# A change to a kernel

A Trainium2 kernel in Tile. Each change is traced through the code before it is run; then its result is given, and at the end why.

## The inputs

From the reference program:

~~~python
D_MODEL = 1024
BATCH = 1
SEQ = 256
DEPTH = 1
HEAD_DIM = 64
N_HEADS_MOBA = 8
N_HEADS_SB = 8
D_MOBA = N_HEADS_MOBA * HEAD_DIM
D_SB = N_HEADS_SB * HEAD_DIM
MOBA_BLOCK = 256
MOBA_TOP_K = 3
Q_CHUNK = 128
ROPE_THETA = 500000.0
ROPE_DIM = HEAD_DIM // 4
D_FF = 2816
FFN_RES = 0.5
EPS = 1e-6
D_IN = 3 * D_MOBA + 3 * D_SB + 2 * D_MODEL
NEG = -1e30
kernel_name = "hybrid_moba_stickbreaking_macaron"
_drawn_inputs = setup_inputs
def setup_inputs(seed: int = 0) -> dict:
    key = jax.random.key(seed)
    ks = jax.random.split(key, 18)
    def w(k, shape, fan_in):
        return jax.random.normal(k, shape, jnp.float32) * fan_in ** -0.5
    def gain(k):
        return 1.0 + 0.05 * jax.random.normal(k, (DEPTH, D_MODEL), jnp.float32)
    return {
        "x": jax.random.normal(ks[0], (BATCH, SEQ, D_MODEL), jnp.float32),
        "positions": jnp.broadcast_to(jnp.arange(SEQ, dtype=jnp.int32), (BATCH, SEQ)),
        "ffn1_norm": gain(ks[1]),
        "ffn1_w_gate": w(ks[2], (DEPTH, D_MODEL, D_FF), D_MODEL),
        "ffn1_w_up": w(ks[3], (DEPTH, D_MODEL, D_FF), D_MODEL),
        "ffn1_w_down": w(ks[4], (DEPTH, D_FF, D_MODEL), D_FF),
        "mix_norm": gain(ks[5]),
        "w_in": w(ks[6], (DEPTH, D_MODEL, D_IN), D_MODEL),
        "b_gate": 0.02 * jax.random.normal(ks[7], (DEPTH, 2 * D_MODEL), jnp.float32),
        "w_branch_moba": w(ks[8], (DEPTH, D_MOBA, D_MODEL), D_MOBA),
        "w_branch_sb": w(ks[9], (DEPTH, D_SB, D_MODEL), D_SB),
        "w_out": w(ks[10], (DEPTH, D_MODEL, D_MODEL), D_MODEL),
        "ffn2_norm": gain(ks[11]),
        "ffn2_w_gate": w(ks[12], (DEPTH, D_MODEL, D_FF), D_MODEL),
        "ffn2_w_up": w(ks[13], (DEPTH, D_MODEL, D_FF), D_MODEL),
        "ffn2_w_down": w(ks[14], (DEPTH, D_FF, D_MODEL), D_FF),
        "final_norm": 1.0 + 0.05 * jax.random.normal(ks[15], (D_MODEL,), jnp.float32),
    }
def setup_inputs(seed=0):
    import zlib
    import numpy as np
    out = dict(_drawn_inputs(seed))
    spreads = {}
    factors = {'b_gate': 8.0, 'ffn2_norm': 3.029}
    for name, (base, spread) in spreads.items():
        noise = np.random.default_rng([zlib.crc32(name.encode()), seed]).standard_normal(out[name].shape)
        drawn = base * np.exp(spread * noise) if base else spread * noise
        out[name] = __import__('jax').numpy.asarray(drawn.astype(out[name].dtype))
    for name, factor in factors.items():
        out[name] = (out[name] * factor).astype(out[name].dtype)
    return out
~~~

## The kernel

This version passes the check below.

~~~python
from contextlib import ExitStack
import concourse.bass as bass
import concourse.tile as tile
from concourse import mybir
from concourse.masks import make_identity
from concourse._compat import with_exitstack
F32 = mybir.dt.float32
F32R = mybir.dt.float32r
BF16 = mybir.dt.bfloat16
I32 = mybir.dt.int32
AF = mybir.ActivationFunctionType
ALU = mybir.AluOpType
AX = mybir.AxisListType
PSUM = bass.MemoryType.PSUM
P = 128
T = 256
D = 1024
FF = 2816
KD = D // P
FB = FF // 256
KF = FF // P
HD = 64
NH = 8
EPS = 1e-6
NEG = -1e30
CH = 2
N_TILES = 376
W_IN = FB * KD + 2 * KF
W_BR = W_IN + 10 * KD
W_OUT = W_BR + 16
W_FFN2 = W_OUT + 2 * KD
TAIL = 4
WB = 10
AHEAD = 7
INV_FREQ = [
    float.fromhex(s)
    for s in (
        "0x1.0p+0", "0x1.8d275ep-3", "0x1.34119p-5", "0x1.ddee9cp-8",
        "0x1.72ba44p-10", "0x1.1f91fp-12", "0x1.be2188p-15", "0x1.5a0f4ep-17",
    )
]
def _inv_two_pi_pieces(n):
    from fractions import Fraction
    rest = 1 / Fraction(
        "6.283185307179586476925286766559005768394338798750211641949889184615632812572417997256"
    )
    out = []
    for _ in range(n):
        e = 0
        while rest * Fraction(2) ** e < 2048:
            e += 1
        piece = Fraction(int(rest * Fraction(2) ** e)) / Fraction(2) ** e
        out.append(float(piece))
        rest -= piece
    return out
TURNS = _inv_two_pi_pieces(5)
TWO_PI = 6.2831850
class Weave:
    def __init__(self):
        self.now = 0
        self.tasks = []
    def add(self, gen, delay=0, long=False):
        self.tasks.append([self.now + delay, gen, long])
    def _step(self, task):
        try:
            d = next(task[1])
        except StopIteration:
            self.tasks.remove(task)
            return True
        task[0] = self.now + max(d, 1)
        return d > 0
    def tick(self):
        self.now += 1
        for task in sorted(self.tasks, key=lambda task: task[2]):
            if task[0] <= self.now and self._step(task):
                return
    def flush(self, long=False):
        while any(long or not task[2] for task in self.tasks):
            self.now += 1
            for task in list(self.tasks):
                if long or not task[2]:
                    self._step(task)
class Weights:
    def __init__(self, nc, pool, stream, gain, bufs, ahead):
        self.nc, self.pool, self.stream, self.gain = nc, pool, stream, gain
        self.bufs, self.ahead = bufs, ahead
        self.loaded = self.ready = self.freed = self.at = 0
        self.raw, self.parts = {}, {}
    def load(self, n):
        while self.loaded < min(n, N_TILES // CH):
            c = self.loaded
            raw = self.pool.tile([P, CH * 512], F32, name=f"raw{c}", tag="raw", bufs=3)
            for j in range(CH if c < 4 else 1):
                s = slice(j * 512, (j + 1) * 512) if c < 4 else slice(0, CH * 512)
                self.nc.sync.dma_start(raw[:, s], self.stream[c, :, s])
            self.raw[c] = raw
            self.loaded += 1
    def split(self):
        i = self.ready
        self.load(i // CH + 1)
        raw = self.raw[i // CH][:, i % CH * 512:i % CH * 512 + 512]
        hi = self.pool.tile([P, 512], F32R, name=f"wh{i}", tag="wh", bufs=self.bufs)
        lo = self.pool.tile([P, 512], F32R, name=f"wl{i}", tag="wl", bufs=self.bufs)
        g = self.gain(i)
        if g is None:
            self.nc.scalar.copy(hi, raw)
            self.nc.vector.tensor_sub(lo, raw, hi.bitcast(F32))
        else:
            self.nc.scalar.activation(hi, raw, AF.Copy, scale=g)
            self.nc.vector.scalar_tensor_tensor(lo, raw, g, hi.bitcast(F32), op0=ALU.mult, op1=ALU.subtract)
        self.parts[i] = hi, lo
        self.ready += 1
        if i % CH == CH - 1:
            del self.raw[i // CH]
            self.load(i // CH + 1 + 3)
    def pump(self):
        if self.ready < min(self.freed + self.bufs, self.at + self.ahead, N_TILES):
            self.split()
    def get(self, i):
        self.at = max(self.at, i)
        while self.ready <= i:
            assert self.ready < self.freed + self.bufs
            self.split()
        return self.parts[i]
    def done(self, i):
        assert i == self.freed
        self.freed += 1
        del self.parts[i]
@with_exitstack
def hybrid_layer_kernel(ctx, tc, x, pos, gains, g_final, bgate, wstream, out):
    nc = tc.nc
    ctx.enter_context(tc.manual_schedule())
    consts = ctx.enter_context(tc.tile_pool(name="consts", bufs=1))
    wpool = ctx.enter_context(tc.tile_pool(name="wpool", bufs=1))
    work = ctx.enter_context(tc.tile_pool(name="work", bufs=1))
    psum = ctx.enter_context(tc.tile_pool(name="psum", bufs=1, space=PSUM))
    def acc_bank(nm):
        return psum.tile([P, 512], F32, name=nm, tag="acc", bufs=3)
    def y_bank(nm):
        return psum.tile([P, 512], F32, name=nm, tag="y", bufs=1)
    def two_banks(nm):
        return psum.tile([P, 1024], F32, name=nm, tag="pr", bufs=2)
    def big(nm, dt=F32R):
        return work.tile([P, 1024], dt, name=nm, tag="big", bufs=24)
    def wide(nm, w=768):
        return work.tile([P, w], F32, name=nm, tag="f", bufs=4)
    def wide_r(nm):
        return work.tile([P, 768], F32R, name=nm, tag="r", bufs=4)
    def row512(nm):
        return work.tile([P, 512], F32, name=nm, tag="tok", bufs=4)
    h = [consts.tile([P, D], F32, name=f"h{t}") for t in range(2)]
    gk = consts.tile([P, 3 * KD], F32, name="gk")
    posi = consts.tile([P, 2], I32, name="posi")
    def gain(i):
        for n, (lo, hi) in enumerate(((0, FB * KD), (W_IN, W_BR), (W_FFN2, W_FFN2 + FB * KD))):
            if lo <= i < hi:
                k = n * KD + (i - lo) % KD
                return gk[:, k:k + 1]
        return None
    W = Weights(nc, wpool, wstream, gain, WB, AHEAD)
    def load_x(t, c):
        s = slice(c * 512, c * 512 + 512)
        nc.sync.dma_start(h[t][:, s], x[t * P:(t + 1) * P, s])
    load_x(0, 0)
    nc.sync.dma_start(gk, gains)
    load_x(0, 1)
    W.load(2)
    load_x(1, 0)
    W.load(3)
    load_x(1, 1)
    nc.sync.dma_start(posi, pos)
    nc.scalar.preload_act_table_set("silu_and_others")
    zeros = consts.tile([P, 512], BF16, name="zeros")
    nc.vector.memset(zeros, 0.0)
    ident = consts.tile([P, P], F32, name="ident")
    make_identity(nc, ident)
    identb = consts.tile([P, P], BF16, name="identb")
    nc.gpsimd.tensor_copy(identb, ident)
    mask_a = consts.tile([P, 2, P], BF16, name="mask_a")
    nc.gpsimd.memset(mask_a, 0.0)
    mask_b = consts.tile([P, 2, P], BF16, name="mask_b")
    nc.gpsimd.memset(mask_b, 0.0)
    for j in range(2):
        nc.gpsimd.affine_select(out=mask_a[:, j, :], in_=mask_a[:, j, :], compare_op=ALU.is_ge, fill=NEG,
                                base=0, pattern=[[-1, P]], channel_multiplier=1)
        nc.gpsimd.affine_select(out=mask_b[:, j, :], in_=mask_b[:, j, :], compare_op=ALU.is_gt, fill=NEG,
                                base=0, pattern=[[1, P]], channel_multiplier=-1)
    ones_f = wide("ones_f", 256)
    nc.gpsimd.memset(ones_f, -1.0)
    nc.gpsimd.affine_select(out=ones_f[:, 0:P], in_=ones_f[:, 0:P], compare_op=ALU.is_ge, fill=0.0,
                            base=0, pattern=[[-1, P]], channel_multiplier=1)
    sums = consts.tile([P, 2 * P], F32R, name="sums")
    nc.gpsimd.tensor_copy(sums, ones_f)
    tri, ones = sums[:, 0:P], sums[:, P:2 * P]
    warm = y_bank("warm")
    def keep_warm(n):
        for _ in range(n):
            nc.tensor.matmul(warm, zeros[:, 0:P], zeros, start=True, stop=True)
    weave = Weave()
    def mm3(o, ah, al, w, first, last):
        wh, wl = w
        nc.tensor.matmul(o, ah, wh, start=first, stop=False)
        nc.tensor.matmul(o, ah, wl, start=False, stop=False)
        nc.tensor.matmul(o, al, wh, start=False, stop=last)
    def unit(o, a, w, first, last):
        mm3(o, a[0], a[1], w, first, last)
        weave.tick()
        W.pump()
    def split(dst_h, dst_l, src, hi_engine=None):
        (hi_engine or nc.scalar.copy)(dst_h, src)
        nc.vector.tensor_sub(dst_l, src, dst_h.bitcast(F32))
    def square(t, ms, cols):
        junk = work.tile([P, D], BF16, name=f"sq_{ms.name}", tag="junk", bufs=1)
        nc.scalar.activation(junk[:, cols], h[t][:, cols], AF.Square, scale=1.0 / 32.0, accum_out=ms)
    def inv_rms(t, nm, r):
        v = consts.tile([P, 4], F32, name=f"v_{nm}{t}")
        m, e = v[:, 0:1], v[:, 1:2]
        square(t, m, slice(0, D))
        yield 4
        nc.vector.tensor_scalar(m, m, EPS, None, op0=ALU.add)
        nc.vector.tensor_scalar(r.bitcast(I32), m.bitcast(I32), -0.5, 1597463007.0, op0=ALU.mult, op1=ALU.add)
        for _ in range(3):
            nc.gpsimd.tensor_mul(e, r, r)
            nc.gpsimd.tensor_mul(e, e, m)
            nc.gpsimd.tensor_scalar(e, e, -0.5, 1.5, op0=ALU.mult, op1=ALU.add)
            nc.gpsimd.tensor_mul(r, r, e)
    class Normed:
        def __init__(self, t, nm):
            self.t, self.nm = t, nm
            self.parts = big(f"{nm}h{t}"), big(f"{nm}l{t}")
            self.r = consts.tile([P, 1], F32, name=f"r_{nm}{t}")
            self.tp = two_banks(f"tp_{nm}{t}")
        def half(self, c, src=None):
            s = slice(c * 512, c * 512 + 512)
            src = h[self.t][:, s] if src is None else src
            for k in range(4):
                nc.tensor.transpose(self.tp[:, c * 512 + k * P:c * 512 + (k + 1) * P], src[:, k * P:(k + 1) * P], ident)
            split(self.parts[0][:, s], self.parts[1][:, s], self.tp[:, s])
        def rms(self, delay=0):
            weave.add(inv_rms(self.t, self.nm, self.r), delay)
        def blk(self, k):
            return [q[:, k * P:(k + 1) * P] for q in self.parts]
    def lagged(n, lag):
        for k in range(n + lag):
            if k < n:
                yield 0, k
            if k >= lag:
                yield 1, k - lag
    def ffn(base, xn, nm, on_half, last=False):
        hts = []
        def hidden(b, banks):
            def evac(t):
                sh = wide(f"sh_{nm}{b}_{t}", 512)
                nc.scalar.activation(sh[:, 0:256], banks[t][:, 0:256], AF.Silu, scale=xn[t].r)
                nc.vector.scalar_tensor_tensor(sh[:, 256:512], banks[t][:, 256:512], xn[t].r, sh[:, 0:256],
                                               op0=ALU.mult, op1=ALU.mult)
                return sh
            return evac
        def transpose_hidden(b, shs):
            tp = two_banks(f"htp_{nm}{b}")
            for j in range(2):
                for t in range(2):
                    nc.tensor.transpose(tp[:, j * 256 + t * P:j * 256 + (t + 1) * P],
                                        shs[t][:, 256 + j * P:256 + (j + 1) * P], ident)
            s = slice(b % 2 * 512, b % 2 * 512 + 512)
            split(hts[b // 2][0][:, s], hts[b // 2][1][:, s], tp[:, 0:512])
            return
            yield
        for b in range(FB):
            if b % 2 == 0:
                hts.append((big(f"hth_{nm}{b}"), big(f"htl_{nm}{b}")))
            banks = {}
            evac = hidden(b, banks)
            shs = [None, None]
            for t, k in lagged(KD, KD if b == 0 else 2):
                if k == 0:
                    banks[t] = acc_bank(f"gu_{nm}{b}_{t}")
                i = base + b * KD + k
                unit(banks[t], xn[t].blk(k), W.get(i), k == 0, k == KD - 1)
                if t == 1:
                    W.done(i)
                if k == KD - 1:
                    shs[t] = evac(t)
            weave.add(transpose_hidden(b, shs), 4)
        base += FB * KD
        banks = {}
        def out_bank(t, c):
            if (t, c) not in banks:
                if (t, c) != (1, 1):
                    banks[t, c] = acc_bank(f"dn_{nm}{t}{c}")
                else:
                    banks[t, c] = two_banks(f"dn_{nm}{t}{c}") if last else y_bank(f"dn_{nm}{t}{c}")
            return banks[t, c]
        def down(t, c, k, i, piece=None):
            o = k % 4 * 256 + t * P
            ht = [q[:, o:o + P] for q in hts[k // 4]]
            w = W.get(i)
            bank = out_bank(t, c)
            if (t, c) == (1, 1) and last:
                for j in range(2) if piece is None else (piece,):
                    mm3(bank[:, j * 512:j * 512 + 256], *ht, [q[:, j * 256:j * 256 + 256] for q in w], k == 0, k == KF - 1)
                weave.tick()
                W.pump()
            else:
                unit(bank, ht, w, k == 0, k == KF - 1)
        def residual(t, c, piece=None):
            if piece is None:
                ps, s = banks[t, c][:, 0:512], slice(c * 512, c * 512 + 512)
            else:
                ps = banks[t, c][:, piece * 512:piece * 512 + 256]
                s = slice(c * 512 + piece * 256, c * 512 + piece * 256 + 256)
            nc.vector.scalar_tensor_tensor(h[t][:, s], ps, 0.5, h[t][:, s], op0=ALU.mult, op1=ALU.add)
        head = KF - TAIL
        for k in range(head):
            for c in range(2):
                for t in range(2):
                    down(t, c, k, base + 2 * k + c)
                W.done(base + 2 * k + c)
        weave.flush()
        for t in range(2):
            for c in range(2):
                pieces = (0, 1) if last and (t, c) == (1, 1) else (None,)
                for piece in pieces:
                    for k in range(head, KF):
                        i = base + 2 * head + c * TAIL + k - head
                        down(t, c, k, i, piece)
                        if t == 1 and piece in (None, 1):
                            W.done(i)
                    residual(t, c, piece)
                    on_half(t, c, piece)
    xn = [Normed(t, "x") for t in range(2)]
    keep_warm(7)
    xn[0].half(0)
    W.split()
    xn[0].half(1)
    keep_warm(6)
    W.split()
    xn[0].rms(1)
    def start_t1():
        for c in range(2):
            xn[1].half(c)
            yield 2
        xn[1].rms(1)
    weave.add(start_t1(), 3)
    cos = consts.tile([P, 2, 16], F32, name="cos")
    sin = consts.tile([P, 2, 16], F32, name="sin")
    def rope_tables():
        g = nc.vector
        pf = consts.tile([P, 2], F32, name="pf")
        g.tensor_copy(pf, posi)
        ang = consts.tile([P, 8, 2], F32, name="ang")
        for i in range(8):
            g.tensor_scalar(ang[:, i, :], pf, INV_FREQ[i], None, op0=ALU.mult)
        yield 1
        ang2 = ang.rearrange("p i t -> p (i t)")
        ah = consts.tile([P, 16], F32R, name="ah")
        g.tensor_copy(ah, ang2)
        parts = consts.tile([P, 2, 16], F32, name="aparts")
        yield 1
        g.tensor_copy(parts[:, 0, :], ah.bitcast(F32))
        g.tensor_sub(parts[:, 1, :], ang2, ah.bitcast(F32))
        parts2 = parts.rearrange("p a b -> p (a b)")
        pr = consts.tile([P, 5, 32], F32, name="pr")
        yield 1
        for i, c in enumerate(TURNS):
            g.tensor_scalar(pr[:, i, :], parts2, c, None, op0=ALU.mult)
        pr2 = pr.rearrange("p a b -> p (a b)")
        rnd = consts.tile([P, 160], F32, name="rnd")
        yield 1
        for magic in (1.5 * 2.0 ** 34, 1.5 * 2.0 ** 23):
            g.tensor_scalar(rnd, pr2, magic, -magic, op0=ALU.add, op1=ALU.add)
            yield 1
            g.tensor_sub(pr2, pr2, rnd)
            yield 1
        f = consts.tile([P, 2, 16], F32, name="turns")
        f2 = f.rearrange("p a b -> p (a b)")
        g.tensor_add(f2, pr[:, 4, :], pr[:, 3, :])
        for i in (2, 1, 0):
            yield 1
            g.tensor_add(f2, f2, pr[:, i, :])
        sc = consts.tile([P, 2, 16], F32, name="sc_turns")
        yield 1
        g.tensor_add(sc[:, 0, :], f[:, 1, :], f[:, 0, :])
        yield 1
        g.tensor_scalar(sc[:, 1, :], sc[:, 0, :], 0.25, None, op0=ALU.add)
        sc2 = sc.rearrange("p a b -> p (a b)")
        magic = 1.5 * 2.0 ** 23
        yield 1
        g.tensor_scalar(rnd[:, 0:32], sc2, magic, -magic, op0=ALU.add, op1=ALU.add)
        yield 1
        g.tensor_sub(sc2, sc2, rnd[:, 0:32])
        trig = consts.tile([P, 2, 8, 2], F32, name="trig")
        yield 2
        nc.scalar.activation(trig.rearrange("p a i t -> p (a i t)"), sc2, AF.Sin, scale=TWO_PI)
        yield 2
        for t in range(2):
            for half in range(2):
                s = slice(half * 8, half * 8 + 8)
                g.tensor_copy(cos[:, t, s], trig[:, 1, :, t])
                g.tensor_scalar(sin[:, t, s], trig[:, 0, :, t], 1.0 if half else -1.0, None, op0=ALU.mult)
    weave.add(rope_tables(), 30)
    un = [None, None]
    def next_norm(dst, nm):
        def on_half(t, c, piece=None):
            def go():
                if dst[t] is None:
                    dst[t] = Normed(t, nm)
                dst[t].half(c)
                if c == 1:
                    dst[t].rms(1)
                return
                yield
            weave.add(go(), 2)
        return on_half
    ffn(0, xn, "f1", next_norm(un, "u"))
    nc.scalar.preload_act_table_set("natural_log_exp_and_others")
    rq = [consts.tile([P, 1], F32, name=f"rq{t}") for t in range(2)]
    def project(bi, evac):
        banks = {}
        for t, k in lagged(KD, KD if bi == 0 else 2):
            if k == 0:
                banks[t] = acc_bank(f"in{bi}_{t}")
                if bi == 0 and t == 1:
                    weave.flush()
            i = W_IN + bi * KD + k
            unit(banks[t], un[t].blk(k), W.get(i), k == 0, k == KD - 1)
            if t == 1:
                W.done(i)
            if k == KD - 1:
                evac(t, banks[t])
    def rotate(dst, t):
        d3 = dst.rearrange("p (h d) -> p h d", d=HD)
        t1 = work.tile([P, NH, 16], F32, name=f"t1_{dst.name}", tag="rot1", bufs=2)
        t2 = work.tile([P, NH, 16], F32, name=f"t2_{dst.name}", tag="rot2", bufs=2)
        g = nc.gpsimd
        g.tensor_mul(t1, d3[:, :, 0:16], cos[:, t, :].unsqueeze(1).to_broadcast([P, NH, 16]))
        g.tensor_mul(t2[:, :, 0:8], d3[:, :, 8:16], sin[:, t, 0:8].unsqueeze(1).to_broadcast([P, NH, 8]))
        g.tensor_mul(t2[:, :, 8:16], d3[:, :, 0:8], sin[:, t, 8:16].unsqueeze(1).to_broadcast([P, NH, 8]))
        g.tensor_add(d3[:, :, 0:16], t1, t2)
    def heads(b0, nm, res, rotary, diagonal):
        for j, which in enumerate("qk"):
            src = {}
            def evac(t, ps, j=j, which=which, src=src):
                dst = row512(f"{which}{nm}{t}")
                if j == 0:
                    if nm == "a":
                        nc.gpsimd.tensor_scalar(rq[t], un[t].r, 0.125, None, op0=ALU.mult)
                    nc.scalar.activation(dst, ps, AF.Copy, scale=rq[t])
                else:
                    nc.scalar.activation(dst, ps, AF.Copy, scale=un[t].r)
                if rotary:
                    rotate(dst, t)
                src[t] = dst
            def turn(which=which, src=src):
                tp = two_banks(f"{which}tp{nm}")
                for pr in range(4):
                    for t in range(2):
                        nc.tensor.transpose(tp[:, pr * 256 + t * P:pr * 256 + (t + 1) * P], src[t][:, pr * P:(pr + 1) * P], ident)
                if which != diagonal:
                    parts = big(f"{which}Th{nm}"), big(f"{which}Tl{nm}")
                    for c in range(2):
                        s = slice(c * 512, c * 512 + 512)
                        split(parts[0][:, s], parts[1][:, s], tp[:, s])
                    res[which] = [[q[:, pr * 256:(pr + 1) * 256] for q in parts] for pr in range(4)]
                else:
                    tp4 = tp.rearrange("p (c t) -> p c t", t=256)
                    for c in range(2):
                        for j in range(2):
                            rows = slice(j * HD, j * HD + HD)
                            dst = [q[rows].rearrange("p (c j t) -> p c j t", c=2, j=2)[:, :, j, :] for q in res["bd"][c]]
                            split(dst[0], dst[1], tp4[rows, c * 2:c * 2 + 2, :])
                    res[which] = [[q[:, pr % 2 * 512:pr % 2 * 512 + 512] for q in res["bd"][pr // 2]] for pr in range(4)]
                return
                yield
            if which == diagonal:
                res["bd"] = [(big(f"bdh{nm}{c}"), big(f"bdl{nm}{c}")) for c in range(2)]
                for c in range(2):
                    for q in res["bd"][c]:
                        for half in range(2):
                            q5 = q[half * HD:(half + 1) * HD].rearrange("p (c j t) -> p c j t", c=2, j=2)
                            nc.gpsimd.memset(q5[:, :, 1 - half, :].bitcast(F32), 0.0)
            project(b0 + j, evac)
            weave.add(turn(), 4)
        vs = big(f"vh{nm}"), big(f"vl{nm}")
        def evac_v(t, ps):
            s = slice(t * 512, t * 512 + 512)
            nc.scalar.activation(vs[0][:, s], ps, AF.Copy, scale=un[t].r)
            nc.vector.scalar_tensor_tensor(vs[1][:, s], ps, un[t].r, vs[0][:, s].bitcast(F32),
                                           op0=ALU.mult, op1=ALU.subtract)
            if t == 1:
                res["v"] = [[q[:, s * 512:(s + 1) * 512] for q in vs] for s in range(2)]
        project(b0 + 2, evac_v)
    def pass3(o, a, b, first, last):
        for i, (p, q) in enumerate(((0, 0), (0, 1), (1, 0))):
            nc.tensor.matmul(o, a[p], b[q], start=first and i == 0, stop=last and i == 2, skip_group_check=True)
    def two(ap, w):
        return ap.rearrange("p (j w) -> p j w", w=w)
    def values(pr, v, w0, w1, y, nm):
        ps = y_bank(f"y_{nm}{pr}")
        ps2 = two(ps, 256)
        pc = slice(pr * P, pr * P + P)
        pass3(ps2, [q[:, pc] for q in v[0]], w0, True, False)
        pass3(ps2[:, :, 128:256], [q[:, pc] for q in v[1]], w1, False, True)
        cs = slice(pr * 256, pr * 256 + 256)
        for j in range(2):
            rows = slice(j * HD, j * HD + HD)
            split(y[0][rows, cs], y[1][rows, cs], ps[rows, j * 256:j * 256 + 256])
    def moba_pair(pr, a, y):
        while "q" not in a or "k" not in a:
            yield 0
        q, k = a["q"][pr], a["k"][pr]
        S = two_banks(f"S{pr}")
        pass3(S[:, 0:512], [e[:, 128:256] for e in q], k, True, False)
        nc.tensor.matmul(two(S[:, 0:512], 256)[:, :, 128:256], identb, mask_a, start=False, stop=True, skip_group_check=True)
        pass3(two(S[:, 512:768], 128), [e[:, 0:128] for e in q], [two(e, 256)[:, :, 0:128] for e in k], True, False)
        nc.tensor.matmul(two(S[:, 512:768], 128), identb, mask_a, start=False, stop=True, skip_group_check=True)
        st = consts.tile([P, 12], F32, name=f"st{pr}")
        nc.vector.reduce_max(st[:, 0:2], two(S[:, 0:512], 256), axis=AX.X, negate=True)
        nc.vector.reduce_max(st[:, 2:4], two(S[:, 512:768], 128), axis=AX.X, negate=True)
        p = wide(f"p{pr}")
        pieces = [slice(0, 256), slice(256, 512), slice(512, 640), slice(640, 768)]
        for i, s in enumerate(pieces):
            nc.scalar.activation(p[:, s], S[:, s], AF.Exp, bias=st[:, i:i + 1], accum_out=st[:, 4 + i:5 + i])
        yield 4
        nc.vector.reciprocal(st[:, 8:12], st[:, 4:8])
        for i, s in enumerate(pieces):
            nc.vector.tensor_scalar(p[:, s], p[:, s], st[:, 8 + i:9 + i], None, op0=ALU.mult)
        yield 4
        tp = two_banks(f"ptp{pr}")
        for i, o in enumerate((512, 0, 128, 640, 256, 384)):
            nc.tensor.transpose(tp[:, i * P:(i + 1) * P], p[:, o:o + P], ident)
        ph, pl = wide_r(f"ph{pr}"), wide_r(f"pl{pr}")
        split(ph, pl, tp[:, 0:768])
        yield 4
        while "v" not in a:
            yield 0
        w = [two(e, 384) for e in (ph, pl)]
        values(pr, a["v"], [e[:, :, 0:256] for e in w], [e[:, :, 256:384] for e in w], y, "a")
    def stick_pair(pr, b, y):
        while "q" not in b or "k" not in b:
            yield 0
        q, k = b["q"][pr], b["k"][pr]
        z = two_banks(f"z{pr}")
        z0, z1 = two(z[:, 0:512], 256), two(z[:, 512:768], 128)
        pass3(z[:, 0:512], [e[:, 0:128] for e in k], q, True, False)
        nc.tensor.matmul(z0[:, :, 0:128], identb, mask_b, start=False, stop=False, skip_group_check=True)
        pass3(z1, [e[:, 128:256] for e in k], [two(e, 256)[:, :, 128:256] for e in q], True, False)
        nc.tensor.matmul(z1, identb, mask_b, start=False, stop=False, skip_group_check=True)
        zz = z[:, 0:768]
        e = wide(f"e{pr}")
        nc.scalar.activation(e, zz, AF.Abs)
        nc.scalar.activation(e, e, AF.Exp, scale=-1.0)
        nc.scalar.activation(e, e, AF.Ln, bias=1.0)
        yield 5
        sp = wide(f"sp{pr}")
        nc.vector.scalar_tensor_tensor(sp, zz, 0.0, e, op0=ALU.max, op1=ALU.add)
        sh, sl = wide_r(f"sh{pr}"), wide_r(f"sl{pr}")
        split(sh, sl, sp, nc.vector.tensor_copy)
        yield 4
        for i, s in enumerate((sh, sl)):
            s1 = two(s[:, 512:768], 128)
            nc.tensor.matmul(z[:, 0:512], tri, s[:, 0:512], start=False, stop=False, skip_group_check=True)
            nc.tensor.matmul(z1, tri, s1, start=False, stop=i == 1, skip_group_check=True)
            nc.tensor.matmul(z0[:, :, 128:256], ones, s1, start=False, stop=i == 1, skip_group_check=True)
        w = wide(f"w{pr}")
        nc.scalar.activation(w, zz, AF.Exp)
        yield 4
        wh, wl = wide_r(f"wwh{pr}"), wide_r(f"wwl{pr}")
        split(wh, wl, w, nc.vector.tensor_copy)
        yield 4
        while "v" not in b:
            yield 0
        values(pr, b["v"], [two(e[:, 0:512], 256) for e in (wh, wl)], [two(e[:, 512:768], 128) for e in (wh, wl)], y, "b")
    a, b, ys = {}, {}, {}
    def lane(j):
        for pr in (j, j + 2):
            if "a" not in ys:
                ys["a"] = big("yah"), big("yal")
            yield from moba_pair(pr, a, ys["a"])
            yield 1
        for pr in (j, j + 2):
            if "b" not in ys:
                ys["b"] = big("ybh"), big("ybl")
            yield from stick_pair(pr, b, ys["b"])
            yield 1
    weave.add(lane(0), 36, long=True)
    weave.add(lane(1), 42, long=True)
    heads(0, "a", a, True, "k")
    heads(3, "b", b, False, "q")
    gates = {}
    for gi in range(4):
        bg = work.tile([P, 512], F32, name=f"bg{gi}", tag="bg", bufs=2)
        src = bgate[gi * 512:(gi + 1) * 512]
        nc.gpsimd.dma_start(bg, bass.AP(tensor=src.tensor, offset=src.offset, ap=[[0, P], [1, 512]]))
        def evac_g(t, ps, gi=gi, bg=bg):
            if gi % 2 == 0:
                gates[gi // 2, t] = big(f"gate{gi}_{t}", F32)
            g = gates[gi // 2, t][:, gi % 2 * 512:gi % 2 * 512 + 512]
            nc.vector.scalar_tensor_tensor(g, ps, un[t].r, bg, op0=ALU.mult, op1=ALU.add)
        project(6 + gi, evac_g)
    merged = {(t, c): row512(f"m{t}{c}") for t in range(2) for c in range(2)}
    def yk(y, k, t):
        return [q[:, k * 256 + t * P:k * 256 + (t + 1) * P] for q in y]
    def gate_half(br, t, c):
        return gates[br, t][:, c * 512:c * 512 + 512]
    for c in range(2):
        banks = {}
        for t, k in lagged(4, 2):
            if k == 0:
                banks[t] = acc_bank(f"ba{t}{c}")
            i = W_BR + c * 4 + k
            unit(banks[t], yk(ys["a"], k, t), W.get(i), k == 0, k == 3)
            if t == 1:
                W.done(i)
        if c == 0:
            weave.flush(long=True)
            for br in range(2):
                for t in range(2):
                    nc.scalar.activation(gates[br, t], gates[br, t], AF.Sigmoid)
        for t in range(2):
            nc.vector.tensor_mul(merged[t, c], banks[t], gate_half(0, t, c))
    mn = [None, None]
    def merge(t, c, ps):
        mb = wide(f"mb{t}{c}", 512)
        nc.vector.tensor_mul(mb, ps, gate_half(1, t, c))
        nc.vector.tensor_add(merged[t, c], merged[t, c], mb)
        def go():
            if mn[t] is None:
                mn[t] = Normed(t, "m")
            mn[t].half(c, merged[t, c])
            return
            yield
        weave.add(go(), 3)
    for t in range(2):
        for c in range(2):
            ps = acc_bank(f"bb{t}{c}")
            for k in range(4):
                i = W_BR + 8 + c * 4 + k
                unit(ps, yk(ys["b"], k, t), W.get(i), k == 0, k == 3)
                if t == 1:
                    W.done(i)
            merge(t, c, ps)
    zn = [None, None]
    on_half = next_norm(zn, "z")
    for c in range(2):
        s = slice(c * 512, c * 512 + 512)
        for t in range(2):
            if (t, c) == (1, 0):
                weave.flush()
            ps = acc_bank(f"wo{t}{c}")
            for k in range(KD):
                i = W_OUT + c * KD + k
                unit(ps, mn[t].blk(k), W.get(i), k == 0, k == KD - 1)
                if t == 1:
                    W.done(i)
            nc.vector.tensor_add(h[t][:, s], ps, h[t][:, s])
            on_half(t, c)
    gB = big("gB", F32)
    nc.gpsimd.dma_start(gB, bass.AP(tensor=g_final.tensor, offset=g_final.offset, ap=[[0, P], [1, D]]))
    fin = {}
    def finish(t, c, piece):
        if c == 0:
            fin[t] = (consts.tile([P, 8], F32, name=f"fin{t}"), [])
            if t == 0:
                nc.scalar.preload_act_table_set("natural_log_exp_and_others")
        st, done = fin[t]
        cols = slice(c * 512, c * 512 + 512) if piece is None else slice(c * 512 + piece * 256, c * 512 + piece * 256 + 256)
        n = len(done)
        square(t, st[:, n:n + 1], cols)
        nc.vector.tensor_mul(h[t][:, cols], h[t][:, cols], gB[:, cols])
        done.append(cols)
        part, m, e, r = st[:, 4:5], st[:, 5:6], st[:, 6:7], st[:, 7:8]
        if n == 0:
            nc.vector.tensor_scalar(part, st[:, 0:1], EPS, None, op0=ALU.add)
        if cols.stop < D:
            if n > 0:
                nc.vector.tensor_add(part, part, st[:, n:n + 1])
            return
        nc.scalar.activation(r, st[:, n:n + 1], AF.Ln, bias=part)
        nc.scalar.activation(r, r, AF.Exp, scale=-0.5)
        nc.vector.tensor_add(m, part, st[:, n:n + 1])
        nc.vector.scalar_tensor_tensor(e, r, m, r, op0=ALU.mult, op1=ALU.mult)
        nc.vector.tensor_scalar(e, e, -0.5, 1.5, op0=ALU.mult, op1=ALU.add)
        nc.vector.tensor_mul(r, r, e)
        rows = slice(t * P, (t + 1) * P)
        o = [row512(f"o{t}{i}") for i in range(2)]
        nc.vector.tensor_scalar(o[0], h[t][:, 0:512], r, None, op0=ALU.mult)
        nc.scalar.activation(o[1], h[t][:, 512:1024], AF.Copy, scale=r)
        nc.sync.dma_start(out[rows, 0:512], o[0])
        nc.scalar.dma_start(out[rows, 512:1024], o[1])
    ffn(W_FFN2, zn, "f2", finish, last=True)
def kernel(**inputs):
    import numpy as np
    import concourse.bacc as bacc
    from concourse.bass_utils import run_bass_kernel_spmd
    a = {k: np.asarray(v) for k, v in inputs.items()}
    def tiles(w, c0, c1):
        return [w[k * P:(k + 1) * P, c0:c1] for k in range(w.shape[0] // P)]
    def ffn_tiles(n):
        g, u, d = a[f"ffn{n}_w_gate"][0], a[f"ffn{n}_w_up"][0], a[f"ffn{n}_w_down"][0]
        res = []
        for b in range(FB):
            c0, c1 = b * 256, (b + 1) * 256
            res += [np.concatenate(z, axis=1) for z in zip(tiles(g, c0, c1), tiles(u, c0, c1))]
        halves = [tiles(d, 0, 512), tiles(d, 512, 1024)]
        for k in range(KF - TAIL):
            res += [halves[0][k], halves[1][k]]
        return res + halves[0][KF - TAIL:] + halves[1][KF - TAIL:]
    st = ffn_tiles(1)
    for b in range(10):
        st += tiles(a["w_in"][0], b * 512, (b + 1) * 512)
    wa, wb, wo = (a[n][0] for n in ("w_branch_moba", "w_branch_sb", "w_out"))
    for w in (wa, wb, wo):
        st += tiles(w, 0, 512) + tiles(w, 512, 1024)
    st += ffn_tiles(2)
    assert len(st) == N_TILES
    stream = np.ascontiguousarray(
        np.stack(st).reshape(N_TILES // CH, CH, P, 512).transpose(0, 2, 1, 3).reshape(N_TILES // CH, P, CH * 512))
    gains = np.ascontiguousarray(
        np.concatenate([a[n][0].reshape(KD, P) for n in ("ffn1_norm", "mix_norm", "ffn2_norm")]).T)
    arrays = {
        "x": np.ascontiguousarray(a["x"][0]),
        "pos": np.ascontiguousarray(a["positions"][0].reshape(2, P).T),
        "gains": gains,
        "g_final": np.ascontiguousarray(a["final_norm"]),
        "bgate": np.ascontiguousarray(a["b_gate"][0]),
        "wstream": stream,
    }
    nc = bacc.Bacc("TRN2", target_bir_lowering=False, num_devices=1)
    aps = {n: nc.dram_tensor(f"in_{n}", v.shape, mybir.dt.from_np(v.dtype), kind="ExternalInput").ap()
           for n, v in arrays.items()}
    out = nc.dram_tensor("out_0", (T, D), F32, kind="ExternalOutput").ap()
    with tile.TileContext(nc) as tc:
        hybrid_layer_kernel(tc, *aps.values(), out)
    r = run_bass_kernel_spmd(nc, [{f"in_{n}": v for n, v in arrays.items()}], core_ids=[0])
    return r.results[0]["out_0"].reshape(1, T, D)
~~~

## The check

Each version is built for the chip and then run in the instruction-level simulator with its race detector on. The run must end, and the outputs must be finite and agree with the reference within bounds. A version can fail by a data race, a semaphore race, a deadlock, NaN or inf, wrong values, a read of memory that it has not written, or a refusal by the build. The simulator fills memory that was never written with NaN and refuses most reads of bytes that still belong to an earlier tile. Tile gives a tile its slot at its first write; tiles of one tag take their slots in the order in which the code first writes them, while other ready work may be reordered; a deadlock over slots is found when the kernel is built.

## Change 1, to the kernel above

~~~diff
--- before.py
+++ after.py
@@ -72,7 +72,7 @@
     def tick(self):
         self.now += 1
         for task in sorted(self.tasks, key=lambda task: task[2]):
-            if task[0] <= self.now and self._step(task):
+            if task[0] <= self.now and self._step(task) and task[2]:
                 return
     def flush(self, long=False):
         while any(long or not task[2] for task in self.tasks):
@@ -81,7 +81,8 @@
                 if long or not task[2]:
                     self._step(task)
 class Weights:
-    def __init__(self, nc, pool, stream, gain, bufs, ahead):
+    def __init__(self, nc, pool, early, stream, gain, bufs, ahead):
+        self.early = early
         self.nc, self.pool, self.stream, self.gain = nc, pool, stream, gain
         self.bufs, self.ahead = bufs, ahead
         self.loaded = self.ready = self.freed = self.at = 0
@@ -89,7 +90,7 @@
     def load(self, n):
         while self.loaded < min(n, N_TILES // CH):
             c = self.loaded
-            raw = self.pool.tile([P, CH * 512], F32, name=f"raw{c}", tag="raw", bufs=3)
+            raw = self.early(f"raw{c}") if c < 6 else self.pool.tile([P, CH * 512], F32, name=f"raw{c}", tag="raw", bufs=3)
             for j in range(CH if c < 4 else 1):
                 s = slice(j * 512, (j + 1) * 512) if c < 4 else slice(0, CH * 512)
                 self.nc.sync.dma_start(raw[:, s], self.stream[c, :, s])
@@ -157,17 +158,18 @@
                 k = n * KD + (i - lo) % KD
                 return gk[:, k:k + 1]
         return None
-    W = Weights(nc, wpool, wstream, gain, WB, AHEAD)
+    W = Weights(nc, wpool, lambda nm: big(nm, F32), wstream, gain, WB, AHEAD)
     def load_x(t, c):
         s = slice(c * 512, c * 512 + 512)
         nc.sync.dma_start(h[t][:, s], x[t * P:(t + 1) * P, s])
     load_x(0, 0)
     nc.sync.dma_start(gk, gains)
     load_x(0, 1)
-    W.load(2)
+    W.load(3)
     load_x(1, 0)
-    W.load(3)
+    W.load(4)
     load_x(1, 1)
+    W.load(6)
     nc.sync.dma_start(posi, pos)
     nc.scalar.preload_act_table_set("silu_and_others")
     zeros = consts.tile([P, 512], BF16, name="zeros")
@@ -216,7 +218,7 @@
         v = consts.tile([P, 4], F32, name=f"v_{nm}{t}")
         m, e = v[:, 0:1], v[:, 1:2]
         square(t, m, slice(0, D))
-        yield 4
+        yield 3
         nc.vector.tensor_scalar(m, m, EPS, None, op0=ALU.add)
         nc.vector.tensor_scalar(r.bitcast(I32), m.bitcast(I32), -0.5, 1597463007.0, op0=ALU.mult, op1=ALU.add)
         for _ in range(3):
@@ -229,13 +231,13 @@
             self.t, self.nm = t, nm
             self.parts = big(f"{nm}h{t}"), big(f"{nm}l{t}")
             self.r = consts.tile([P, 1], F32, name=f"r_{nm}{t}")
-            self.tp = two_banks(f"tp_{nm}{t}")
         def half(self, c, src=None):
             s = slice(c * 512, c * 512 + 512)
             src = h[self.t][:, s] if src is None else src
+            tp = two_banks(f"tp_{self.nm}{self.t}{c}")[:, 0:512]
             for k in range(4):
-                nc.tensor.transpose(self.tp[:, c * 512 + k * P:c * 512 + (k + 1) * P], src[:, k * P:(k + 1) * P], ident)
-            split(self.parts[0][:, s], self.parts[1][:, s], self.tp[:, s])
+                nc.tensor.transpose(tp[:, k * P:(k + 1) * P], src[:, k * P:(k + 1) * P], ident)
+            return lambda: split(self.parts[0][:, s], self.parts[1][:, s], tp)
         def rms(self, delay=0):
             weave.add(inv_rms(self.t, self.nm, self.r), delay)
         def blk(self, k):
@@ -281,7 +283,7 @@
                     W.done(i)
                 if k == KD - 1:
                     shs[t] = evac(t)
-            weave.add(transpose_hidden(b, shs), 4)
+            weave.add(transpose_hidden(b, shs), 6)
         base += FB * KD
         banks = {}
         def out_bank(t, c):
@@ -289,7 +291,9 @@
                 if (t, c) != (1, 1):
                     banks[t, c] = acc_bank(f"dn_{nm}{t}{c}")
                 else:
-                    banks[t, c] = two_banks(f"dn_{nm}{t}{c}") if last else y_bank(f"dn_{nm}{t}{c}")
+                    banks[t, c] = y_bank(f"dn_{nm}{t}{c}")
+                    if last:
+                        banks[t, c] = banks[t, c], two_banks(f"dn_{nm}{t}{c}b")
             return banks[t, c]
         def down(t, c, k, i, piece=None):
             o = k % 4 * 256 + t * P
@@ -298,7 +302,7 @@
             bank = out_bank(t, c)
             if (t, c) == (1, 1) and last:
                 for j in range(2) if piece is None else (piece,):
-                    mm3(bank[:, j * 512:j * 512 + 256], *ht, [q[:, j * 256:j * 256 + 256] for q in w], k == 0, k == KF - 1)
+                    mm3(bank[j][:, 0:256], *ht, [q[:, j * 256:j * 256 + 256] for q in w], k == 0, k == KF - 1)
                 weave.tick()
                 W.pump()
             else:
@@ -307,7 +311,7 @@
             if piece is None:
                 ps, s = banks[t, c][:, 0:512], slice(c * 512, c * 512 + 512)
             else:
-                ps = banks[t, c][:, piece * 512:piece * 512 + 256]
+                ps = banks[t, c][piece][:, 0:256]
                 s = slice(c * 512 + piece * 256, c * 512 + piece * 256 + 256)
             nc.vector.scalar_tensor_tensor(h[t][:, s], ps, 0.5, h[t][:, s], op0=ALU.mult, op1=ALU.add)
         head = KF - TAIL
@@ -329,18 +333,20 @@
                     residual(t, c, piece)
                     on_half(t, c, piece)
     xn = [Normed(t, "x") for t in range(2)]
-    keep_warm(7)
-    xn[0].half(0)
+    keep_warm(5)
+    xn[0].half(0)()
     W.split()
-    xn[0].half(1)
+    half1 = xn[0].half(1)
     keep_warm(6)
-    W.split()
-    xn[0].rms(1)
+    for _ in range(3):
+        W.split()
+    half1()
+    xn[0].rms(2)
     def start_t1():
         for c in range(2):
-            xn[1].half(c)
+            xn[1].half(c)()
             yield 2
-        xn[1].rms(1)
+        xn[1].rms(4)
     weave.add(start_t1(), 3)
     cos = consts.tile([P, 2, 16], F32, name="cos")
     sin = consts.tile([P, 2, 16], F32, name="sin")
@@ -405,7 +411,7 @@
             def go():
                 if dst[t] is None:
                     dst[t] = Normed(t, nm)
-                dst[t].half(c)
+                dst[t].half(c)()
                 if c == 1:
                     dst[t].rms(1)
                 return
@@ -627,7 +633,7 @@
         def go():
             if mn[t] is None:
                 mn[t] = Normed(t, "m")
-            mn[t].half(c, merged[t, c])
+            mn[t].half(c, merged[t, c])()
             return
             yield
         weave.add(go(), 3)
~~~

### Trace

1. The diff in order.
 - `tick`: only a long task whose step reports progress ends the tick.
 - `Weights`: `raw0..raw5` come from `big(nm, F32)` (tag `big`, 24 slots, 4 KiB per partition). Later ones keep tag `raw`, 3 slots.
 - Preload calls: `W.load(3)`, `W.load(4)`, `W.load(6)`.
 - `inv_rms`: `yield 4` becomes `yield 3`.
 - `Normed`: one `pr` tile per half instead of one for both. `half` returns a closure that does the split.
 - `transpose_hidden`: delay 4 becomes 6.
 - `out_bank` in the last FFN: (1,1) becomes the pair `y_bank`, `two_banks`. `down` and `residual` index it.
 - Prologue: fewer warm matmuls, deferred `half1()`, four weight splits, `rms(2)` and `rms(4)`.
 - `next_norm` and `merge` call the closure.

2. `tick`. It iterates over the list made by `sorted`, so `self.tasks.remove` inside `_step` is safe. A short task no longer ends the tick, so due tasks run no later than before. Tasks added during a tick are not in the snapshot and run from the next one. Long tasks sort last and still advance at most one productive step per tick.

3. Early raw tiles. `raw0..raw3` get two DMAs of 512 columns each, and `raw4` and `raw5` get one of 1024. `split` reads 512 columns at `i % CH * 512`, all written. `big` is defined above the `Weights` call. After i=1, 3, 5, `self.load(i // CH + 1 + 3)` asks for 4, 5, 6, already loaded. i=7 loads raw6, i=9 raw7, i=11 raw8, which fill the three `raw` slots. i=13 loads raw9 just after the last read of raw6, the earlier holder. The lookahead has no cycle.

4. Does `big` overflow in the first FFN? Raw 6, x parts 4, hidden parts 6 pairs = 12: 22 even if nothing is freed. The u parts add 4, total 26. The raws are last read at split 11 and x at block 10, both issued before the first u write in the tail. Even a ring order puts u1 on raw0 and raw1. No wait points forward.

5. `big` in the mixer. u 4, a: q 2, bd 4, v 2; b: bd 4, k 2, v 2; ya 2, yb 2 = 24. Gates add 4. If the eight slots of a are freed before gate 0 is written, the gates fit. Gate evacuation begins after 96 units. Lanes start at 36 and 42, and each runs two moba pairs of about 13 ticks, with v at 48, so they end near 70. Lanes are now only faster. The 20 left hold.

6. Prologue readiness, with `now` = 0. `rms(2)`: square at tick 2, and `yield 3` gives r at tick 5. `evac(0)` follows tick 8. `start_t1`: half 0 at tick 3, half 1 at tick 5, and at tick 7 `rms(4)` sets 11. Square at 11, r at 14. The first t=1 unit uses x1 after tick 8, and `evac(1)` comes after tick 16. Every reader follows its writer in code, so Tile supplies the waits. The margin for r1 is two ticks.

7. Is any part read before the deferred `half1()`? Between `half1 = xn[0].half(1)` and the call come only warm matmuls in the y bank and `W.split()`. The closure keeps its own `tp` and `s`. Its pr tile takes the second slot while the first goes free. The next pr write is in tick 3, after the call. Splits made: 1+3 = 4, under 10 buffers. In block 0, `get` reaches 7 and `pump` stops at freed+10 = 10; the assert holds.

8. Are all closures invoked? `xn[0].half(0)()`, `half1()`, `xn[1].half(c)()`, `dst[t].half(c)()`, `mn[t].half(c, merged[t, c])()`. No other `half(` call or `self.tp` use remains.

9. u, m and z timing. The last u half starts at tick 2 of project 0 and the t=1 use follows `weave.flush()` at k=0. For m, t=1 follows the flush at `(1, 0)`; mn[0]'s second half is due three ticks into the eight units of t=1. For z there is no flush: half at tick 2, rms at 3, r at 6; z1 is first read at unit 9 and r1 after 16. Closed.

10. Delay 6. `sh` tiles use tag `f`, 4 slots; blocks b and b+1 need 2+2, and the transpose at tick 6 precedes the next evacuation at about 14. Block 10's transpose lands at tick 6 of `down`, while its output is first used at k=20, past the flush at `head` = 18.

11. pr slots in the lanes. On tick 36 the k `turn` may now be followed at once by lane 0's `S`. `ktp` is released by splits already issued. `z` is held across steps, one per lane, filling both slots. Could another pr tile be written then? The b turns must be over (`"q" not in b or "k" not in b`), the other lane's `ptp` exists only when that lane has no `z`, and the m tiles come after `weave.flush(long=True)`. No cycle. Tags `f` and `r` need at most 2 per lane.

12. Last FFN bank pair. For j=0 `bank[0][:, 0:256]` is the y bank, for j=1 it is the first bank of a pr tile. Each starts at k==0 and stops at k==21, so no `first_mm` clears the other's bits; the Trainium skill's PSUM page states that clearing stays within the bank. The last y user, `values`, is finished. The pr tile is written in the fourth unit and `htp_f2` block 10 at tick 6 takes the other slot. `residual` reads `banks[t, c][piece][:, 0:256]`. There `piece` is None only for non-pair banks, and in the first FFN (1,1) stays a plain y bank. Piece 0's DVE read is in another bank from piece 1's matmuls.

13. Space and legality. Tag sizes are unchanged: PSUM 3+1+4 = 8 banks, SBUF the same pools. `gates` and `gB` already mix F32 with F32R in `big`, and the splits write F32R as before.

14. No fault was found. The riskiest new access is the early raw data in `big` slots reused by later F32R tiles, closed by the count of 22 before any reuse and by Tile's release waits. Next is the bank pair, closed by the matching indices in `down` and `residual`. The forecast is a pass.

Verdict before the run: it passes the check (chance of passing: 92 in 100).

### Result

The version passed the check.

## Why change 1 passed

A near version read memory that it had not written, or went out of bounds:

~~~text
RuntimeError: Attempt to read data for sbuf tensor r_x0_129 (id: 25) accessed memory that's uninitialized
~~~

From that version to this one:

~~~diff
--- before.py
+++ after.py
@@ -73,5 +73,5 @@
         self.now += 1
         for task in sorted(self.tasks, key=lambda task: task[2]):
-            if task[0] <= self.now and self._step(task):
+            if task[0] <= self.now and self._step(task) and task[2]:
                 return
     def flush(self, long=False):
@@ -219,5 +219,5 @@
         m, e = v[:, 0:1], v[:, 1:2]
         square(t, m, slice(0, D))
-        yield 4
+        yield 3
         nc.vector.tensor_scalar(m, m, EPS, None, op0=ALU.add)
         nc.vector.tensor_scalar(r.bitcast(I32), m.bitcast(I32), -0.5, 1597463007.0, op0=ALU.mult, op1=ALU.add)
@@ -342,5 +342,5 @@
         W.split()
     half1()
-    xn[0].rms(5)
+    xn[0].rms(2)
     def start_t1():
         for c in range(2):
~~~

The weave decides in code order whether `r` is written before it is read. In block 0, `lagged(KD, KD if b == 0 else 2)` issues eight t=0 units, each with one `weave.tick()`. Then `shs[t] = evac(t)` reads `xn[0].r` as the activation scale.

`inv_rms` writes `r` only after its yield, so that step must run by tick 8. With `xn[0].rms(2)` and `yield 3`, the square runs at tick 2 and `r` is written at tick 5. The read follows tick 8, which leaves three ticks.

The near version has `xn[0].rms(5)` and `yield 4`. Its square runs at tick 5 and its `r` step at tick 9, during the first t=1 unit. The Silu activation, already issued after tick 8, therefore reads `r_x0` before anything writes it. The message names `r_x0_129` as uninitialized; the reading instruction is likely that activation.

Of the lines that differ, the start delay and the yield matter: either `rms(2)` with `yield 4` (tick 6) or `rms(5)` with `yield 3` (tick 8) would also be in time (not run). The `tick` edit does not move this step, since the `inv_rms` task was added before `start_t1`.

The rule that an unwritten tile may as a rule not be read comes from the check and the message; the tick counts come from the code.

The trace in hindsight. The forecast was right. Step 6 decided it: "`yield 3` gives r at tick 5. `evac(0)` follows tick 8", and its count for t=1, `r` at 14 against a read after 16, also holds on a recount. 

Step 14 put the `big` slot reuse first as the riskiest access. The near run shows that the order of the `r` write was the place that broke, and step 6 had already closed it. The pass settles for this build the open doubts over `big` slots, the `pr` slots of the lanes and the pair of banks in the last FFN. It settles nothing about the chip.

To carry over. When a change moves the start delay or a yield of a generator driven by ticks, and no other task's step ends a tick ahead of it and no flush comes between, add delay and yields to get the tick of its write, and compare that with the number of ticks issued before the first reader in code order.
